# A change to a kernel

A Trainium2 kernel in raw Bass. Each change is traced through the code before it is run; then its result is given, and at the end why.

## The inputs

From the reference program:

~~~python
D_MODEL = 1024
BATCH = 1
SEQ = 256
DEPTH = 2
DEC_BATCH = 8
DEC_SEQ = 8
PAST_LEN = 2048
PAGE_SIZE = 128
PLE_DIM = 256
W_POOL = 512
POOL_WINDOWS = (2, 4, 8, 16)
N_POOL_GROUPS = 4
POOL_GROUP = W_POOL // N_POOL_GROUPS
POOL_BUF = max(POOL_WINDOWS) - 1
W_SCONV = 512
SCONV_K = 3
W_CCONV = 512
CCONV_K = 31
D_FF = 2816
N_BRANCH = 3
IN_COLS = W_POOL + 3 * W_SCONV + 2 * W_CCONV + N_BRANCH * D_MODEL
EPS = 1e-6
kernel_name = "hybrid_pool_shortconv_conformer_decoder_step"
~~~

The reference program's inputs, by name, type and shape:

~~~text
x_prompt: float32 [1, 256, 1024]
x_sample: float32 [8, 8, 1024]
p_prompt: float32 [2, 1, 256, 256]
p_sample: float32 [2, 8, 8, 256]
state_pool: float32 [2, 8, 15, 512]
state_sconv: float32 [2, 8, 2, 512]
state_cconv: float32 [2, 8, 30, 512]
g_f1_pre: float32 [2, 1024]
w_f1_gate: float32 [2, 1024, 2816]
w_f1_up: float32 [2, 1024, 2816]
w_f1_down: float32 [2, 2816, 1024]
g_f1_post: float32 [2, 1024]
g_mix_pre: float32 [2, 1024]
w_in: float32 [2, 1024, 6144]
pool_w: float32 [2, 4, 128, 128]
pool_scale: float32 [2, 512]
w_pool_out: float32 [2, 512, 1024]
sc_conv: float32 [2, 3, 512]
w_sc_out: float32 [2, 512, 1024]
cf_conv: float32 [2, 31, 512]
cf_conv_b: float32 [2, 512]
cf_ln_g: float32 [2, 512]
cf_ln_b: float32 [2, 512]
w_cf_out: float32 [2, 512, 1024]
w_o: float32 [2, 1024, 1024]
g_mix_post: float32 [2, 1024]
g_f2_pre: float32 [2, 1024]
w_f2_gate: float32 [2, 1024, 2816]
w_f2_up: float32 [2, 1024, 2816]
w_f2_down: float32 [2, 2816, 1024]
g_f2_post: float32 [2, 1024]
g_ple_pre: float32 [2, 1024]
w_ple_gate: float32 [2, 1024, 1024]
w_ple_proj: float32 [2, 256, 1024]
g_ple_post: float32 [2, 1024]
g_final: float32 [1024]
~~~

## The kernel

This version passes the check below. Parts that the changes do not touch are left out, as marked.

~~~python
from contextlib import ExitStack
import concourse.bass as bass
from concourse import mybir
F32 = mybir.dt.float32
F32R = mybir.dt.float32r
ALU = mybir.AluOpType
ACT = mybir.ActivationFunctionType
P = 128
DEPTH = 2
D = 1024
DFF = 2816
W = 512
PLE = 256
SEQ, NSEQ, SLEN = 256, 8, 8
T = SEQ + NSEQ * SLEN
TPAD = 384
DT, FT, WT, PT = D // P, DFF // P, W // P, PLE // P
# ... lines 18 to 22 left out
PHASES = [("f1_up", FT // 2, DT), ("f1_dn", DT // 2, FT // 2),
# ... lines 24 to 27 left out
          ("pg", 2, DT)]
# ... lines 29 to 34 left out
_MOVED = [("f1_up", 4 * PAIRS["f1_up"]), ("glu", 8), ("short", 8), ("pool", 4), ("bgate", 4),
          ("gate0", 8), ("out0", 8), ("gate1", 6), ("poolw", 4), ("gate1b", 2), ("out1", 8),
          ("gate2", 8), ("out2", 8), ("f2_up", 4 * PAIRS["f2_up"]), ("pg", 8)]
MOVED0 = {n: sum(k for _, k in _MOVED[:i]) for i, (n, _) in enumerate(_MOVED)}
NMOVED = sum(k for _, k in _MOVED)
_SQ = [("post1", DT), ("pre1", DT), ("ln", WT), ("post2", DT), ("pre2", DT),
       ("post3", DT), ("pre3", DT), ("post4", DT), ("pre4", DT)]
# ... lines 42 to 49 left out
SIG0 = {"f1": 0, "glu": FT, "gate0": FT + WT, "gate1": FT + WT + DT, "gate2": FT + WT + 2 * DT,
        "f2": FT + WT + 3 * DT, "pg": 2 * FT + WT + 3 * DT}
# ... lines 52 to 70 left out
def trunk(nc, x, par, side, early, w_proj, g_rows, streams, y, states):
    with ExitStack() as ctx:
        def sb(name, cols, dt=F32, where=ctx):
            return where.enter_context(nc.sbuf_tensor(name, [P, *cols], dt))
# ... lines 75 to 89 left out
        ssq = sb("ssq", [TPAD])
# ... lines 91 to 94 left out
        ones = ones_r[:, :].bitcast(F32)
# ... lines 96 to 112 left out
        bg = sb("bg", [WT, T])
# ... lines 114 to 120 left out
        gate = sb("gate", [DT, T])
        ps = ctx.enter_context(nc.psum_tensor("ps", [P, 8, 512], F32))
        STATB = 7
        bc = ps[:, STATB, 64:64 + T]
# ... lines 125 to 130 left out
        mixer_raw = gate[:, :, :].rearrange("p k t -> p (k t)")[:, 0:MIXER_W]
# ... lines 132 to 136 left out
        early_raw = bg[:, :, :].rearrange("p k t -> p (k t)")[:, 0:EARLY_W]
        proj_raw = gate[:, :, :].rearrange("p k t -> p (k t)")[:, EARLY * T:EARLY * T + PROJ]
        second_raw = [t[:, :, :].rearrange("p k t -> p (k t)")[:, 0:2 * HALF["f1_up"]].rearrange("p (h n) -> p h n", h=2)
                      for t in (gate, f)]
# ... lines 141 to 161 left out
        squared = sem("squared")
        f_out = sem("f_out")
        summed = sem("summed")
# ... lines 165 to 242 left out
        SPREAD = ("post1", "post2", "post3", "pre3", "post4")
        WIDE = (None, "pre1", "ln", "pre2")
        PIECE = [slice(c * 2 * P, (c + 1) * 2 * P) for c in range(4)]
# ... lines 246 to 250 left out
        def v_sq(L, name, m):
            return L * NSQ + (m + 1 if name is None else DT + SQ0[name] + m + 1)
# ... lines 253 to 286 left out
        CHASE_SQ = [bg[:, i, :] for i in range(WT)] + [cc[:, i, :] for i in range(WT)]
        cbuf_flat = cbuf[:, :, :].rearrange("p k w -> p (k w)")
        abuf_flat = abuf[:, :, :].rearrange("p k w -> p (k w)")
        HT = [cbuf_flat[:, i * CW:(i + 1) * CW] for i in range(4)] + [abuf_flat[:, 0:CW]]
        HT_ORDER, HT_BANK = (0, 1, 4, 2, 3), {0: 1, 1: 2, 4: 4, 2: 5, 3: 6}
        QT_BANK = (4, 5, 0, 1, 6)
        G_ROW = [hist[:, (2 if c is None else c) * CW:(3 if c is None else c + 1) * CW] for _, c in CHUNKS]
        HG = [bg[:, :, :].rearrange("p k t -> p (k t)")[:, 0:CW], cc[:, :, :].rearrange("p k t -> p (k t)")[:, 0:CW]]
        SQ_OUT = win[:, :, :].rearrange("p k w -> p (k w)")[:, 0:CW]
        SQ_OUT_DVE = cc[:, :, :].rearrange("p k t -> p (k t)")[:, CW:2 * CW]
        LAST = DEPTH - 1
        acc, fold = pmf[:, 0:len(CHUNKS)], meanw
        sbuf_flat = sbuf[:, :, :].rearrange("p k w -> p (k w)")
        H_TAIL, Q_TAIL = [sbuf_flat[:, n * CW:(n + 1) * CW].rearrange("p (m a t) -> p m a t", m=4, a=2) for n in range(2)]
        LAST_SQ = bg[:, :, :].rearrange("p k t -> p (k t)")[:, CW:CW + TPAD]
        def tokens_of(t, tail, m, chunk):
            b, c = CHUNKS[chunk]
            if c is None:
                return tail[:, m, :, :].rearrange("p a t -> p (a t)")
            return t[:, 4 * c + m, b * P:(b + 1) * P]
        POOL_X = (0, 2, 4, 6)
        win_flat = win[:, :, :].rearrange("p k w -> p (k w)")
# ... lines 309 to 314 stand in the diff
            def load_x(c, k0, k1):
                cols = slice(DT + k0 * T if k0 else 0, DT + k1 * T)
                sp.dma_start(h_all[:, cols], x[:, cols]).then_inc(x_in[c], 16)
            def load_first(c, half, n):
                src = streams["f1_up"][half // 2, :, :].rearrange("p (h n) -> p h n", h=2)
                at = half % 2
                sp.dma_start(raw[:, half:half + n, PIECE[c]], src[:, at:at + n, PIECE[c]]).then_inc(first_raw_in[c, half], 16)
            def load_second(s):
                src = streams["f1_up"][2 + s, :, :].rearrange("p (h n) -> p h n", h=2)
                sp.dma_start(second_raw[s], src).then_inc(second_in[s], 16)
            def load_pair(L, ph, pair):
                src = streams[ph]
                for s in range(2):
                    sp.wait_ge(w_lo, L * NHALF + 4 * (PAIR0[ph] + pair) + 2 * s + 2)
                    row = (L * PAIRS[ph] + pair) * 2 + s
                    sp.dma_start(raw[:, 2 * s:2 * s + 2, 0:HALF[ph]],
                                 src[bass.ds(row, 1), :, :].rearrange("a p (h n) -> (a p) h n", h=2)
                                 ).then_inc(raw_in[s], 16)
            load_x(0, 0, 1)
            load_first(0, 0, 1)
# ... lines 335 to 342 left out
            sp.dma_start(pars[:, 0:FIRST_G], par[:, 0:FIRST_G]).then_inc(pars_in, 16)
            sp.dma_start(pars[:, COUNTS:NPAR], par[:, COUNTS:NPAR]).then_inc(pars_in, 16)
# ... lines 345 to 358 left out
                    if ph == "wo":
                        sp.wait_ge(moved, v_moved(L, "out1", DT - 1))
                        sp.dma_start(early_raw, w_proj[bass.ds(L, 1), :, MIXER_W:MIXER_W + EARLY_W].rearrange("a p n -> (a p) n")).then_inc(early_proj_in, 16)
                    if ph == "f2_dn":
                        sp.wait_ge(moved, v_moved(L, "out2", DT - 1))
                        sp.dma_start(proj_raw, w_proj[bass.ds(L, 1), :, MIXER_W + EARLY_W:].rearrange("a p n -> (a p) n")).then_inc(proj_in, 16)
                        sp.wait_ge(kept_back, L + 1)
                    if n > 2:
                        with sp.Fori(0 if ph != "f1_up" else 1 if L else 2, n) as i:
                            load_pair(L, ph, i)
                    else:
                        for i in range(n):
                            load_pair(L, ph, i)
                if L + 1 < DEPTH:
                    load_pair(L + 1, "f1_up", 0)
            sp.wait_ge(stored, 16 * (DEPTH + 1))
            sp.dma_start(hist[:, 0:3 * CW], g_rows).then_inc(rows_in, 16)
            for n, i in enumerate((2, 3, 4)):
                sp.wait_ge(y_dve, n + 1)
                sp.dma_start(y[:, i * CW:(i + 1) * CW], HT[i]).then_inc(stored, 16)
# ... lines 379 to 385 stand in the diff
                pe.matmul(out, whi, rhs_hi, start=start, stop=False, skip_group_check=True)
                pe.matmul(out, whi, rhs_lo, start=False, stop=False, skip_group_check=True)
                return pe.matmul(out, wlo, rhs_hi, start=False, stop=stop, skip_group_check=True)
            def wait_half(L, ph, pair, j):
                pe.wait_ge(w_lo, v_half(L, ph, pair, j) + 4)
            def pair_of_x(L, ph, pair, moved0, between={}, stat=None, banks_free=False, xl=None, inside={}):
                for j in range(4):
                    wait_half(L, ph, pair, j)
                    if j < 3 and banks_free:
                        pass
                    else:
                        pe.wait_ge(moved, moved0 + j - 4)
                    for k in range(DT):
                        if xl is not None and j == 0:
                            pe.wait_ge(x_ready, xl + k + 1)
                        if (j, k) in inside:
                            inside[j, k](L, stat)
                        mm = products(ps[:, j, 0:T], j, k * P, x_hi[:, k, :], x_lo[:, k, :], k == 0, k == DT - 1)
                    mm.then_inc(halves_done, 1)
                    if j in between:
                        between[j](L, stat)
            def first_pair(L, ph, xl, new_hi):
# ... lines 408 to 413 left out
                def with_hi(j, k):
                    w = slice(k * P, (k + 1) * P)
                    out = ps[:, FIRST_BANKS[j], 0:T]
                    pe.matmul(out, w_hi_sb[:, j, w], x_hi[:, k, :], start=k == 0, stop=False, skip_group_check=True)
                    pe.matmul(out, w_lo_sb[:, j, w], x_hi[:, k, :], start=False, stop=False, skip_group_check=True)
                def with_lo(j, k):
                    return pe.matmul(ps[:, FIRST_BANKS[j], 0:T], w_hi_sb[:, j, k * P:(k + 1) * P], x_lo[:, k, :],
                                     start=False, stop=k == DT - 1, skip_group_check=True)
# ... lines 422 to 438 left out
                if ph == "pg":
                    pe.wait_ge(proj_act, (L + 1) * PROJ_ACT)
                for k in range(DT):
                    if ph == "pg" and k == 5:
                        if L == LAST:
# ... lines 444 to 448 left out
            def warm(n):
                for _ in range(n):
                    pe.matmul(ps[:, 0, 0:P], ones[:, :], ones[:, :], start=True, stop=True)
# ... lines 452 to 455 left out
                    mm = pe.transpose(ps[:, HT_BANK[i], m * P:(m + 1) * P], tokens_of(h, H_TAIL, m, i), ident[:, :])
                mm.then_inc(turned, 1)
            def turn_rest_of_h(L, _):
                pe.wait_ge(moved, v_moved(L, "pg", 2))
                for i in HT_ORDER[2:]:
                    turn_h(i)
            def turn_q(i, m):
                mm = pe.transpose(ps[:, QT_BANK[i], m * P:(m + 1) * P], tokens_of(f, Q_TAIL, m, i), ident[:, :])
                if m == 3:
                    mm.then_inc(q_turned, 1)
            def keep_warm(n, cols=T):
                for _ in range(n):
                    pe.matmul(ps[:, FIRST_BANKS[2], 0:cols], pw_hi[:, 0:P], p_hi[:, 0:cols], start=True, stop=True)
            def sums(L, name):
                n = WT if name == "ln" else DT
                tailed = name in TAILED
                pe.wait_ge(summed, v_sq(L, name, n - 1))
                for t in range(3):
                    mm = pe.matmul(ps[:, STATB, t:t + 1], ssq[:, t * P:(t + 1) * P], ones[:, 0:1], start=t == 0,
# ... lines 475 to 481 stand in the diff
                        mm = pe.matmul(ps[0:n, STATB, t:t + 1], sq[:, 1, t * P:t * P + n], ones[:, 0:1], start=False,
                                       stop=True, skip_group_check=True)
                mm.then_inc(stat_full, 1)
            def wide_sums(L, name):
                if name == "pre1":
                    pe.wait_ge(summed, v_sq(L, name, DT - 1))
                    pe.matmul(bc, ones, ssq[:, 0:T], start=True, stop=True).then_inc(stat_full, 1)
                    return
                pe.wait_ge(sum_split, v_sum(L, name))
                pe.matmul(bc, ones_r[:, :], sum_hi, start=True, stop=False)
                pe.matmul(bc, ones_r[:, :], sum_lo, start=False, stop=True).then_inc(stat_full, 1)
            def spread(L, name):
                pe.wait_ge(rinv_ready, v_stat(L, name))
                for t in range(3):
                    mm = pe.transpose(ps[:, STATB, 64 + t * P:64 + (t + 1) * P], rinv[:, t:t + 1].broadcast_to([P, P]),
                                      ident[:, :])
                mm.then_inc(bc_full, 1)
            def project(L, q, parts=range(3 * PT)):
                whi, wlo, at = ((mixer_hi, mixer_lo, q) if q < MIXER else
                                (early_hi, early_lo, q - MIXER) if q < EARLY else (proj_hi, proj_lo, q - EARLY))
                out = ps[:, PROJ_BANKS[q], 0:T]
                for i in parts:
# ... lines 504 to 506 left out
                    mm = pe.matmul(out, (wlo if term == 2 else whi)[:, c:c + P], pl if term == 1 else ph,
                                   start=i == 0, stop=i == 3 * PT - 1, skip_group_check=True)
# ... lines 509 to 533 left out
            def very_first_pair():
                def with_hi(j, k):
# ... lines 536 to 539 left out
                    pe.matmul(out, whi, x_hi[:, k, :], start=k == 0, stop=False, skip_group_check=True)
                    pe.matmul(out, whi, x_lo[:, k, :], start=False, stop=False, skip_group_check=True)
                def with_lo(j, k):
                    return pe.matmul(ps[:, FIRST_BANKS[j], 0:T], w_lo_sb[:, j, k * P:(k + 1) * P], x_hi[:, k, :],
                                     start=False, stop=k == DT - 1, skip_group_check=True)
# ... lines 545 to 563 left out
            def last_post4():
                L = LAST
# ... lines 566 to 570 left out
                pe.wait_ge(moved, v_moved(L, "pg", 5))
# ... lines 572 to 577 left out
                for t in range(3):
                    pe.matmul(ps[:, STATB, t:t + 1], ssq[:, t * P:(t + 1) * P], ones[:, 0:1], start=t == 0, stop=False, skip_group_check=True)
                pe.wait_ge(squared, v_sq(L, "post4", DT - 1))
                for t in range(3):
                    mm = pe.matmul(ps[:, STATB, t:t + 1], LAST_SQ[:, t * P:(t + 1) * P], ones[:, 0:1], start=False, stop=True, skip_group_check=True)
# ... lines 583 to 587 left out
            def last_sums():
                pe.wait_ge(root_ready, v_stat(LAST, "post4"))
                pe.wait_ge(fold_ready, 2)
                pe.wait_ge(moved, v_moved(LAST, "pg", DT - 1))
                for i, (b, c) in enumerate(CHUNKS):
# ... lines 593 to 596 left out
                    mm = pe.matmul(ps[:, STATB, b:b + 1], (fold if c is None else ident)[:, :], acc[:, i:i + 1],
                                   start=i == 0, stop=i >= 2, skip_group_check=True)
# ... lines 599 to 602 left out
            for L in range(DEPTH):
# ... lines 604 to 674 left out
                project(L, MIXER)
                spread(L, "post2")
                for q in range(MIXER + 1, EARLY):
                    project(L, q)
                first_pair(L, "f2_up", v_x(L, "b2", -1), (1, L, "b2"))
                pe.wait_ge(early_dve, L + 1)
                pe.wait_ge(early_act, (L + 1) * (EARLY - MIXER - 1))
                pair_of_x(L, "f2_up", 1, v_moved(L, "f2_up", 4), stat="pre2", banks_free=True, inside={(0, 7): wide_sums})
                with pe.Fori(2, PAIRS["f2_up"]) as i:
                    pair_of_x(L, "f2_up", i, v_moved(L, "f2_up", 4 * i))
                down(L, "f2_dn", v_moved(L, "f2_up", 4 * PAIRS["f2_up"] - 3), 1, 2)
                sums(L, "post3")
                pe.wait_ge(proj_split, L + 1)
                project(L, EARLY, range(4))
                spread(L, "post3")
                project(L, EARLY, range(4, 3 * PT))
                for q in range(EARLY + 1, DT):
                    project(L, q)
                pe.wait_ge(proj_act, L * PROJ_ACT + 1)
# ... lines 694 to 700 stand in the diff
                    keep_warm(WARM_X, T // 2)
            last_post4()
            last_sums()
        @block.scalar
        def _(act):
            def split(L, ph, pair, j):
                src = raw[:, j, :]
                if second_pair(L, ph, pair):
                    src = second_raw[j // 2][:, j % 2, :]
                if j % 2 == 0:
                    if second_pair(L, ph, pair):
                        act.wait_ge(second_in[j // 2], 16)
                    else:
                        act.wait_ge(raw_in[j // 2], (L * NPAIR + PAIR0[ph] + pair - 1) * 16)
                act.wait_ge(halves_done, v_half(L, ph, pair, j))
                n = HALF[ph]
                act.activation(w_hi_sb[:, j, 0:n], src[:, 0:n], ACT.Copy).then_inc(w_hi, 1)
            def square(src, L, name, m, par):
                act.wait_ge(summed, v_sq(L, name, m - 2))
                act.activation(sq[:, par, :], src, ACT.Square).then_inc(squared, 1)
            def finish_root(L, name):
# ... lines 722 to 725 left out
                act.activation(root[:, :], ps[:, STATB, 0:3], ACT.Sqrt, bias=e, scale=twice / width).then_inc(root_ready, 1)
# ... lines 727 to 733 left out
            def output(src, L, name, m, par, gain):
                square(src, L, name, m, par)
# ... lines 736 to 738 left out
            def last_output(src, L, name, m, par, gain, nxt):
                square(src, L, name, m, par)
                act.activation(f[:, m, :], src, ACT.Copy, scale=cur[:, COL[gain] + m:COL[gain] + m + 1]).then_inc(f_out, 1)
                finish_root(L, name)
                split(*nxt, 3)
            def keep_product(L, q):
                act.wait_ge(proj_done, L * DT + q + 1)
                act.activation(gate[:, q, :], ps[:, PROJ_BANKS[q], 0:T], ACT.Copy).then_inc(early_act if q < EARLY else proj_act, 1)
# ... lines 747 to 751 left out
            def chase(L, n, pre, gain):
# ... lines 753 to 758 left out
                for m in range(1, DT + 1):
# ... lines 760 to 773 left out
                    act.activation(CHASE_SQ[m - 1], h[:, m - 1, :], ACT.Square).then_inc(squared, 1)
# ... lines 775 to 782 left out
            def keep_turned(n):
                i = HT_ORDER[n]
                act.wait_ge(turned, n + 1)
                act.activation(HT[i], ps[:, HT_BANK[i], :], ACT.Copy).then_inc(h_kept, 1)
            def gain(L, q):
                c = COL["g_ple_post"] + q
                act.activation(f[:, q, :], gate[:, q, :], ACT.Copy, scale=cur[:, c:c + 1]).then_inc(gained, 1)
            def keep_norm(L, pre, ph):
                n = 2 if ph == "pg" else 3
                for j in range(2 if pre is None and L == 0 else 0, n):
                    split(L, ph, 1, j)
                if ph == "pg" and L == LAST:
                    keep_turned(0)
                    keep_turned(1)
# ... lines 797 to 800 left out
                for j in range(n, 3 if ph == "pg" else 4):
# ... lines 802 to 805 left out
            def up_step(L, ph, nxt, pair, prev_pair, split_from=0):
                for j in range(4):
                    if j >= split_from:
                        split(L, nxt, pair, j)
                    if j % 2 == 1:
                        sigmoid(sg[:, j // 2, :], ga[:, j // 2, :], L, ph, 4 * prev_pair + j - 1)
            def down_step(L, ph, nxt, pair, prev_pair, name, gain, last=False):
                for j in range(4):
                    if j >= 2:
                        act.wait_ge(halves_done, v_half(L, ph, prev_pair, j) + 4)
                        if j == 3 and last:
                            last_output(ps[:, 1, 0:T], L, name, DT - 1, 1, gain, (L, nxt, pair))
                            break
                        output(ps[:, j % 2, 0:T], L, name, 2 * prev_pair + j % 2, j % 2, gain)
                    split(L, nxt, pair, j)
# ... lines 821 to 853 left out
            def gates(L, ph, group, name, m0, nxt, pair):
                for j in range(4):
                    split(L, nxt, pair, j)
                    sigmoid(gate[:, m0 + j, :], ga[:, j % 2, :], L, group, j)
# ... lines 858 to 861 left out
            def first_split(c, j):
                half = j if (c, j) in first_raw_in else j // 2 * 2
                act.wait_ge(first_raw_in[c, half], 16)
                cols, signal = PIECE[c], first_hi if c < 3 else w_hi
                act.activation(w_hi_sb[:, j, cols], raw[:, j, cols], ACT.Copy).then_inc(signal, 1)
            def first_square(m):
                if m >= 2:
                    act.wait_ge(summed, m - 1)
                act.activation(sq[:, m % 2, :], h[:, m, :], ACT.Square).then_inc(squared, 1)
# ... lines 871 to 895 left out
            for L in range(DEPTH):
                tap_of_3 = iter(range(1, CK))
                nxt_layer = (L + 1, "f1_up", 0) if L + 1 < DEPTH else None
# ... lines 899 to 903 left out
                for pair in range(2):
                    nxt = [("glu", 1), ("short", 0)][pair]
                    for j in range(4):
                        if pair:
                            split(L, nxt[0], nxt[1], j)
# ... lines 909 to 911 left out
                for nxt in (("short", 1), ("pool", 0), ("bgate", 0), ("gate0", 0)):
                    for j in range(4):
                        split(L, *nxt, j)
                        product3(L)
                gates(L, "gate0", "gate0", "gate0", 0, "gate0", 1)
                for j in range(4):
                    split(L, "out0", 0, j)
                    sigmoid(gate[:, 4 + j, :], ga[:, j % 2, :], L, "gate0", 4 + j)
# ... lines 920 to 923 left out
                for j in range(4):
                    split(L, "gate1", 1, j)
                    sigmoid(gate[:, j, :], ga[:, j % 2, :], L, "gate1", j)
                    product3(L)
                for j in range(4):
                    split(L, "out1", 0, j)
                    sigmoid(gate[:, 4 + j, :], ga[:, j % 2, :], L, *(("gate1", 4 + j) if j < 2 else ("gate1b", j - 2)))
# ... lines 931 to 937 left out
                for j in range(4):
                    split(L, "gate2", 1, j)
                    if j < 2:
                        for t in (2 * j, 2 * j + 1):
                            act.wait_ge(ln_step, L * 3 * WT + t + 1)
                            square(cc[:, t, :], L, "ln", t, t % 2)
                    sigmoid(gate[:, j, :], ga[:, j % 2, :], L, "gate2", j)
# ... lines 945 to 953 left out
                for j in range(4):
                    split(L, "out2", 0, j)
                    sigmoid(gate[:, 4 + j, :], ga[:, j % 2, :], L, "gate2", 4 + j)
# ... lines 957 to 965 left out
                        act.activation(x_hi[:, m, :], f[:, m, :], ACT.Copy).then_inc(xhi_ready, 1)
                act.preload_act_table(ACT.Sqrt)
                split(L, "wo", 0, 3)
                for pair, nxt in ((0, ("wo", 1)), (1, ("f2_up", 0))):
                    for j in range(4):
                        if (pair, j) == (0, 1):
                            act.wait_ge(early_proj_in, L * 16 + 16)
                            act.activation(early_hi, early_raw, ACT.Copy).then_inc(early_proj_hi, 1)
                        act.wait_ge(halves_done, v_half(L, "wo", pair, j) + 4)
                        if pair == 1 and j == 3:
                            last_output(ps[:, 3, 0:T], L, "post2", DT - 1, 1, "g_mix_post", (L, "f2_up", 0))
                            break
                        output(ps[:, j, 0:T], L, "post2", 4 * pair + j, j % 2, "g_mix_post")
                        split(L, *nxt, j)
                chase(L, 1, "pre2", "g_f2_pre")
                keep_norm(L, "pre2", "f2_up")
                act.wait_ge(staged, L * 6 + 6)
                act.dma_start(states[bass.ds(L, 1), :, :].rearrange("a p n -> (a p) n"), hist[:, :]).then_inc(stored, 16)
                ffn(L, "f2_up", "f2_dn", "pg", "post3", "g_f2_post")
# ... lines 985 to 1004 stand in the diff
                    gain(L, DT - 1)
                finish_root(L, "post4")
                if nxt_layer:
                    split(*nxt_layer, 3)
                if nxt_layer:
                    chase(L, 3, "pre4", "g_next")
            for i in range(len(CHUNKS) - 1):
                act.wait_ge(h_new, i + 1)
                if i:
                    act.wait_ge(chunk_sq, i)
                act.activation(SQ_OUT, HT[i], ACT.Square, accum_out=acc[:, i:i + 1]).then_inc(chunk_sq, 1)
            finish_root(DEPTH, None)
            act.wait_ge(rinv_ready, v_stat(DEPTH, None))
            for i in range(2):
                act.wait_ge(hg_ready, i + 1)
                b = CHUNKS[i][0]
                act.activation(HG[i], HG[i], ACT.Copy, scale=rinv[:, b:b + 1]).then_inc(y_act, 1)
            for i in range(2):
                act.wait_ge(y_act, i + 1)
                act.dma_start(y[:, i * CW:(i + 1) * CW], HG[i]).then_inc(stored, 16)
            act.wait_ge(stored, 16 * (DEPTH + 1 + len(CHUNKS)))
        @block.vector
        def _(dve):
            def split(L, ph, pair, j):
                src = raw[:, j, :]
                if second_pair(L, ph, pair):
                    src = second_raw[j // 2][:, j % 2, :]
                dve.wait_ge(w_hi, v_half(L, ph, pair, j))
# ... lines 1033 to 1039 stand in the diff
                ends = name in TAILED and isinstance(m, int) and m == DT - 2
                if first:
# ... lines 1042 to 1048 stand in the diff
                dve.wait_ge(sum_part, v_sum(L, name))
                dve.tensor_tensor(sum_lo, ssq[:, 0:T], sum_hi.bitcast(F32), ALU.subtract).then_inc(sum_split, 1)
            def invert(L, name):
                dve.wait_ge(root_ready, v_stat(L, name))
                dve.reciprocal(rinv[:, :], root[:, :]).then_inc(rinv_ready, 1)
            def invert_all(L, name):
                dve.wait_ge(root_ready, v_stat(L, name))
                row = (pmf if name == "ln" else rb)[:, :]
                dve.reciprocal(row, row).then_inc(rinv_ready, 1)
            def keep_product(L, q):
                dve.wait_ge(proj_done, L * DT + q + 1)
                dve.tensor_copy(gate[:, q, :], ps[:, PROJ_BANKS[q], 0:T]).then_inc(early_dve, 1)
            def ple_h(i, scaled_step):
                c = COL["g_ple_post"] + i
                dve.scalar_tensor_tensor(h[:, i, :], scaled_step, cur[:, c:c + 1], h[:, i, :], ALU.mult, ALU.add).then_inc(h_ready, 1)
            def boundary(L, n, b, post, pre, gain, nxt):
                g = COL[gain]
                before = L * 4 * DT + n * DT
                steps = [ps[:, b, 0:T] for b in STEP_BANKS[n]]
                def step(i):
                    if i >= len(steps):
                        dve.wait_ge(h_ready, before + i - len(steps) + 1)
                    dve.tensor_tensor(steps[i % len(steps)], (f if n < 3 else gate)[:, i, :], bc, ALU.mult).then_inc(step_t, 1)
                def new_h(i):
                    dve.wait_ge(step_t, before + i + 1)
                    if n < 3:
                        dve.tensor_tensor(h[:, i, :], h[:, i, :], steps[i % len(steps)], ALU.add).then_inc(h_ready, 1)
                    else:
                        ple_h(i, steps[i % len(steps)])
                def x_low(m):
                    if m == 0:
                        dve.wait_ge(x0_hi, L * 4 + n + 1)
                    else:
                        dve.wait_ge(xhi_ready, v_xhi(L, b, m))
                    dve.scalar_tensor_tensor(x_lo[:, m, :], h[:, m, :], cur[:, g + m:g + m + 1],
# ... lines 1084 to 1095 stand in the diff
                if n == 1:
                    dve.wait_ge(early_dve, L + 1)
                step(0)
                new_h(0)
                dve.wait_ge(h_ready, before + 1)
                dve.tensor_scalar(x_hi[:, 0, :], h[:, 0, :], cur[:, g:g + 1], None, ALU.mult).then_inc(x0_hi, 1)
                step(1)
                new_h(1)
                for i in range(2, DT):
                    step(i)
                    new_h(i)
                    if i - 1 not in POOL_X:
                        x_low(i - 1)
                x_low(DT - 1)
                split(*nxt, 3)
                if n == 2:
                    for m in range(5, DT):
                        dve.wait_ge(squared, v_sq(L, pre, m))
                        if m > 5:
                            dve.wait_ge(summed, v_sq(L, pre, m - 2))
                        dve.tensor_tensor(ssq[:, 0:T], CHASE_SQ[4] if m == 5 else ssq[:, 0:T], CHASE_SQ[m], ALU.add
                                          ).then_inc(summed, 5 if m == 5 else 1)
                    dve.wait_ge(summed, v_sq(L, pre, DT - 2))
                    dve.wait_ge(pool_sq, 3 * L + 3)
                    dve.tensor_tensor(ssq[:, 0:T], ssq[:, 0:T], CHASE_SQ[0], ALU.add).then_inc(summed, 1)
                    split(L, "pg", 1, 0)
                else:
                    for m in range(DT):
                        if m == DT // 2:
                            split(nxt[0], nxt[1], 1, 0)
                        add_square(L, pre, m, None, CHASE_SQ[m])
# ... lines 1127 to 1141 left out
            def up_step(L, ph, which, nxt, pair, prev_pair, banks, split_from=0):
                for j in range(4):
# ... lines 1144 to 1148 left out
                    if j >= split_from:
                        split(L, nxt, pair, j)
            def down_step(L, nxt, pair, prev_pair, name, last=False):
                for j in range(4):
                    if j == 2 or j == 3 and not (last and name in TAILED):
                        add_square(L, name, 2 * prev_pair + j % 2, j % 2)
                    if j < 3 or not last:
                        split(L, nxt, pair, j)
# ... lines 1157 to 1175 left out
            def gate_step(L, ph, group, pair, nxt, sname, m0, banks=range(4), taps=(), short=False):
                for j in range(4):
# ... lines 1178 to 1180 left out
                    split(L, *nxt, j)
# ... lines 1182 to 1186 left out
            def long_taps(L, n):
                for _ in range(n):
# ... lines 1189 to 1193 left out
                    for i in range(2):
# ... lines 1195 to 1197 left out
                        if k == 0:
# ... lines 1199 to 1201 left out
                            dve.tensor_scalar(dst, src, cur[:, c:c + 1], cur[:, b:b + 1], ALU.mult, ALU.add).then_inc(tap, 1)
                        else:
                            dve.wait_ge(tap, L * NTAP + 2 * TAP_AT[k - 1, t] + i + 1)
                            dve.scalar_tensor_tensor(dst, src, cur[:, c:c + 1], before, ALU.mult, ALU.add).then_inc(tap, 1)
            NC3 = (2 * SK + 1) * WT
            def short_conv(L, t):
                dve.wait_ge(cv_ready, L * WT + t + 1)
                for k in range(SK):
                    c = COL["sc_conv"] + k * WT + t
                    for i in range(2):
# ... lines 1212 to 1217 left out
                        else:
                            dve.wait_ge(c3, L * NC3 + 2 * SK * t + 2 * (k - 1) + i + 1)
                            dve.scalar_tensor_tensor(dst, src, cur[:, c:c + 1], before, ALU.mult, ALU.add).then_inc(c3, 1)
            def short_gate(L, t):
                dve.wait_ge(c3, L * NC3 + 2 * SK * (t + 1))
                dve.wait_ge(moved, v_moved(L, "bgate", t))
                dve.tensor_tensor(f[:, t, :], f[:, t, :], bg[:, t, :], ALU.mult).then_inc(c3, 1)
            dve.memset(ssq[:, T:TPAD], 0.0).then_inc(w_lo, 4)
            dve.memset(ones[:, :], 1.0).then_inc(moved, 4)
# ... lines 1227 to 1229 left out
            def first_split(c, j):
                cols, signal = PIECE[c], first_lo if c < 3 else w_lo
# ... lines 1232 to 1235 left out
                dve.tensor_tensor(w_lo_sb[:, j, cols], raw[:, j, cols], w_hi_sb[:, j, cols].bitcast(F32),
# ... lines 1237 to 1246 left out
            for c in (1, 2, 3):
# ... lines 1248 to 1251 left out
                if c < 3:
                    add_square(0, None, 2 * c - 2, 0)
                    add_square(0, None, 2 * c - 1, 1)
            split(0, "f1_up", 1, 0)
            add_square(0, None, 4, 0)
            add_square(0, None, 5, 1)
            split(0, "f1_up", 1, 1)
            add_square(0, None, 6, 0)
            add_square(0, None, 7, 1)
            split_sum(0, None)
            dve.wait_ge(pars_in, 32)
            for L in range(DEPTH):
                todo = iter(TAPS)
                nxt_layer = (L + 1, "f1_up", 0) if L + 1 < DEPTH else None
# ... lines 1266 to 1272 left out
                for n, (ph, pair, nxt) in enumerate([("glu", 0, ("glu", 1)), ("glu", 1, ("short", 0)),
                                                     ("short", 0, ("short", 1)), ("short", 1, ("pool", 0))]):
                    for j in range(4):
# ... lines 1276 to 1279 left out
                        if n or j >= 3:
                            split(L, *nxt, j)
# ... lines 1282 to 1290 left out
                for j in range(4):
                    dve.wait_ge(halves_done, v_half(L, "bgate", 0, j) + 4)
                    move(bg[:, j, :], j)
# ... lines 1294 to 1299 left out
                for j in range(4):
                    dve.wait_ge(halves_done, v_half(L, "out0", 0, j) + 4)
                    for m in (2 * j, 2 * j + 1):
                        dve.wait_ge(sig, v_sig(L, "gate0", m))
                        dve.tensor_tensor(f[:, m, :], ps[:, m % 4, 0:T], gate[:, m, :], ALU.mult).then_inc(moved, 1)
# ... lines 1305 to 1319 left out
                def add_branch(b, nxt, xlo):
                    for j in range(4):
# ... lines 1322 to 1325 left out
                        for m in (2 * j, 2 * j + 1):
                            dve.wait_ge(sig, v_sig(L, f"gate{b}", m))
# ... lines 1328 to 1330 left out
                            dve.tensor_tensor(gb[:, m % 2, :], ps[:, m % 4, 0:T], gate[:, m, :], ALU.mult).then_inc(moved, 1)
# ... lines 1332 to 1334 left out
                        split(L, *nxt, j)
# ... lines 1336 to 1342 left out
                for j in range(4):
# ... lines 1344 to 1349 left out
                    if j < 2:
                        add_square(L, "ln", 2 * j, 0)
                        add_square(L, "ln", 2 * j + 1, 1)
# ... lines 1353 to 1357 left out
                for t in range(WT):
                    dve.wait_ge(ln_sig, L * WT + t + 1)
                    g, b = COL["cf_ln_g"] + t, COL["cf_ln_b"] + t
                    dve.tensor_scalar(cc[:, t, :], cc[:, t, :], cur[:, g:g + 1], cur[:, b:b + 1], ALU.mult, ALU.add).then_inc(ln_step, 1)
# ... lines 1362 to 1374 left out
                for pair, nxt in ((0, ("wo", 1)), (1, ("f2_up", 0))):
                    for j in range(4):
                        if pair == 0 or j < 3:
                            add_square(L, "post2", 4 * pair + j, j % 2)
                            split(L, *nxt, j)
                        if (pair, j) == (0, 1):
                            dve.wait_ge(early_proj_hi, L + 1)
                            dve.tensor_tensor(early_lo, early_raw, early_hi.bitcast(F32), ALU.subtract).then_inc(early_proj_split, 1)
                boundary(L, 1, "b2", "post2", "pre2", "g_f2_pre", (L, "f2_up", 0))
                keep_norm(L, 2, "pre2", "f2_up")
                ffn(L, "f2_up", "f2_dn", "pg", 1, "post3")
                boundary(L, 2, "b3", "post3", "pre3", "g_ple_pre", (L, "pg", 0))
                keep_norm(L, 3, "pre3", "pg")
                def embed(m):
                    dve.wait_ge(sig, v_sig(L, "pg", m))
                    dve.tensor_tensor(gate[:, m, :], gate[:, m, :], sg[:, m % RING3, :], ALU.mult).then_inc(ple_out, 1)
                dve.wait_ge(kept_back, L + 1)
                for m in range(DT):
                    pair, j = divmod(m, 4)
                    dve.wait_ge(halves_done, v_half(L, "pg", pair, j) + 4)
                    if m >= 2:
                        dve.wait_ge(sig, v_sig(L, "pg", m - 2))
                    move(ga[:, m % 2, :], (FIRST_BANKS if pair == 0 else range(4))[j])
                    if 1 <= m <= 4:
# ... lines 1399 to 1417 stand in the diff
                    dve.tensor_tensor(sq[:, 1, :], gate[:, DT - 1, :], gate[:, DT - 1, :], ALU.mult).then_inc(squared, 1)
                if nxt_layer:
                    boundary(L, 3, "b4", "post4", "pre4", "g_next", nxt_layer)
            invert(LAST, "post4")
            dve.wait_ge(rinv_ready, v_stat(LAST, "post4"))
            dve.wait_ge(h_kept, 5)
            for i, (b, c) in enumerate(CHUNKS):
                dve.wait_ge(q_turned, i + 1)
                dve.scalar_tensor_tensor(HT[i], ps[:, QT_BANK[i], :], rinv[:, b:b + 1], HT[i], ALU.mult, ALU.add).then_inc(h_new, 1)
            dve.wait_ge(h_new, len(CHUNKS))
            dve.scalar_tensor_tensor(SQ_OUT_DVE, HT[4], 1.0, HT[4], ALU.mult, ALU.mult, accum_out=acc[:, 4:5]).then_inc(last_chunk_sq, 1)
            invert(DEPTH, None)
            dve.wait_ge(rinv_ready, v_stat(DEPTH, None))
            dve.wait_ge(rows_in, 16)
            for i in (2, 3, 4):
                b = CHUNKS[i][0]
                dve.scalar_tensor_tensor(HT[i], HT[i], rinv[:, b:b + 1], G_ROW[i], ALU.mult, ALU.mult).then_inc(y_dve, 1)
        @block.gpsimd
        def _(pool):
# ... lines 1437 to 1453 left out
            def boundary_x(L, n):
# ... lines 1455 to 1459 left out
                if n == 2:
                    for i in (1, 2, 3):
                        wait_alone(squared, v_sq(L, "pre3", i))
                        if i > 1:
                            wait_alone(pool_sq, 3 * L + i - 1)
                        pool.tensor_tensor(CHASE_SQ[0], CHASE_SQ[0], CHASE_SQ[i], ALU.add).then_inc(pool_sq, 1)
# ... lines 1466 to 1468 left out
            def add3(L, n=1):
                for _ in range(n):
# ... lines 1471 to 1476 left out
                    pool.tensor_tensor(cc[:, 3, :], cc[:, 3, :], sg[:, k % RING3, :], ALU.add).then_inc(tap3, 1)
            def pooling(L, g):
# ... lines 1479 to 1482 left out
                for k in range(g + 1):
                    a, d = 2 * (1 << k) - 1, 1 << k
                    dst = win[:, k % 2, :]
                    pool.tensor_tensor(dst[:, a:wide], src[:, a:wide], src[:, a - d:wide - d], ALU.add).then_inc(pstep, 1)
# ... lines 1487 to 1520 left out
            for L in range(DEPTH):
# ... lines 1522 to 1574 left out
                def add_branch(b):
                    for m in range(DT):
# ... lines 1577 to 1579 left out
                        pool.tensor_tensor(f[:, m, :], f[:, m, :], gb[:, m % 2, :], ALU.add).then_inc(added, 1)
                for t in range(1, WT):
# ... lines 1582 to 1586 left out
                    pool.tensor_tensor(pmf[:, :], cc[:, 0, :] if t == 1 else pmf[:, :], cc[:, t, :], ALU.add).then_inc(ln_sum, 1)
# ... lines 1588 to 1597 left out
                pool.tensor_copy(gate[:, 0:MIXER, :], raw[:, 0:MIXER, KEPT]).then_inc(kept_back, 1)
# ... lines 1599 to 1604 left out
            wait_alone(h_ready, LAST * 4 * DT + 3 * DT)
# ... lines 1606 to 1610 left out
            for a in (0, P // 2):
                pool.tensor_tensor(fold[:, a:a + P // 2], ident[:, 0:P // 2], ident[:, P // 2:P], ALU.add).then_inc(fold_ready, 1)
# ... lines 1613 to 1616 left out
def _tiles(w, rows, cols):
    w = w.reshape(*w.shape[:-2], rows, P, cols, P)
# ... lines 1619 to 1624 left out
def _layout(i):
# ... lines 1626 to 1638 left out
    gate = lambda n: z[:, 6 * WT + n * DT:6 * WT + (n + 1) * DT]
    st["glu"], st["short"] = _slots(pairs(blk(4), blk(5))), _slots(pairs(blk(1), blk(3)))
    st["pool"], st["bgate"] = _slots(blk(0)), _slots(blk(2))
    for n, (b, w) in enumerate(((1, "w_sc_out"), (0, "w_pool_out"), (2, "w_cf_out"))):
        st[f"gate{n}"] = _slots(gate(b))
# ... lines 1644 to 1647 left out
    st["pg"] = _slots(_tiles(i["w_ple_gate"], DT, DT).swapaxes(1, 2))
    proj = _tiles(i["w_ple_proj"], PT, DT).transpose(0, 3, 2, 1, 4).reshape(DEPTH, P, -1)
    def cols(a):
        return a.reshape(-1, P).T
    nxt = np.concatenate([i["g_f1_pre"][1:], i["g_final"][None]])
    blocks = []
    for l in range(DEPTH):
        src = dict({n: i[n][l] for n, _ in _COLS if n != "g_next"}, g_next=nxt[l])
        blocks += [cols(src[n]) for n, _ in _COLS]
# ... lines 1657 to 1661 left out
    par = np.concatenate(blocks, 1)
# ... lines 1663 to 1665 left out
    x = np.concatenate([cols(i["g_f1_pre"][0]), feature_major(i["x_prompt"], i["x_sample"], DT)], 1)
# ... lines 1667 to 1678 left out
    arrays = dict(g_rows=rows, x=x, par=par, side=side, early=np.concatenate([p, pw], 2), proj=proj, **{f"w_{k}": v for k, v in st.items()})
# ... lines 1680 to 1710 left out
~~~

## The check

Each version is built for the chip and then run in the instruction-level simulator with its race detector on. The run must end, and the outputs must be finite and agree with the reference within bounds. A version can fail by a data race, a semaphore race, a deadlock, NaN or inf, wrong values, a read of memory that it has not written, or a refusal by the build. The simulator fills memory that was never written with NaN and refuses most reads of bytes that still belong to an earlier tile.

## Change 1, to the kernel above

~~~diff
--- before.py
+++ after.py
@@ -309,6 +309,7 @@
         SCALED_H = {0: pmf[:, :], 2: pmf[:, :], 4: win_flat[:, 0:T], 6: win_flat[:, T:2 * T]}
         def v_pool_x(L, n, m):
             return (L * 4 + n) * len(POOL_X) + POOL_X.index(m) + 1
+        POST4_ALONE = (5, 6)
         TAILED = ("post1", "post2", "post3", "post4")
         @block.sync
         def _(sp):
@@ -379,7 +380,7 @@
             sp.wait_ge(stored, 16 * (DEPTH + 1 + len(CHUNKS)))
         @block.tensor
         def _(pe):
-            WARM_SIG, WARM_ROOT, WARM_X = 6, 3, 9
+            WARM_ROOT, WARM_X = 3, 9
             WARM_FIRST = 9
             def products(out, w, n, rhs_hi, rhs_lo, start, stop):
                 whi, wlo = w_hi_sb[:, w, n:n + P], w_lo_sb[:, w, n:n + P]
@@ -475,7 +476,12 @@
                                    stop=not tailed, skip_group_check=True)
                 if tailed:
                     if name == "post4":
-                        keep_warm(WARM_ROOT)
+                        for m in POST4_ALONE:
+                            pe.wait_ge(squared, v_sq(L, name, m))
+                            for t in range(3):
+                                n = min(P, T - t * P)
+                                pe.matmul(ps[0:n, STATB, t:t + 1], bg[:, m - POST4_ALONE[0], t * P:t * P + n], ones[:, 0:1],
+                                          start=False, stop=False, skip_group_check=True)
                     pe.wait_ge(squared, v_sq(L, name, n - 1))
                     for t in range(3):
                         n = min(P, T - t * P)
@@ -694,7 +700,6 @@
                 first_pair(L, "pg", v_x(L, "b3", -1), (2, L, "b3"))
                 pair_of_x(L, "pg", 1, v_moved(L, "pg", 4), stat="pre3", banks_free=True, inside={(0, 1): spread, (2, 0): turn_rest_of_h} if L == LAST else {(0, 1): spread})
                 if L < LAST:
-                    keep_warm(WARM_SIG)
                     sums(L, "post4")
                     keep_warm(WARM_ROOT)
                     spread(L, "post4")
@@ -985,20 +990,24 @@
                 chase(L, 2, "pre3", "g_ple_pre")
                 keep_norm(L, "pre3", "pg")
                 for m in range(DT):
-                    if m == 2:
+                    if m == (1 if nxt_layer else 2):
                         split(L, "pg", 1, 3)
+                    if nxt_layer and m in (5, DT - 1):
+                        split(*nxt_layer, 0 if m == 5 else 2)
                     sigmoid(sg[:, m % RING3, :], ga[:, m % 2, :], L, "pg", m)
                     for q in ((m - 1,) if m < 4 else (m - 1, m) if m == 4 else (m,) if m < DT - 1 else ()):
                         if q >= 0:
                             act.wait_ge(ple_out, L * DT + q + 1)
-                            square(gate[:, q, :], L, "post4", q, q % 2)
+                            if nxt_layer and q in POST4_ALONE:
+                                act.activation(bg[:, q - POST4_ALONE[0], :], gate[:, q, :], ACT.Square).then_inc(squared, 1)
+                            else:
+                                square(gate[:, q, :], L, "post4", q, q % 2)
                             if L == LAST:
                                 gain(L, q)
-                    if 4 <= m < DT - 1:
-                        if nxt_layer:
-                            split(*nxt_layer, m - 4)
-                        else:
-                            keep_turned(m - 2)
+                    if nxt_layer and m == 5:
+                        split(*nxt_layer, 1)
+                    if L == LAST and 4 <= m < DT - 1:
+                        keep_turned(m - 2)
                 act.preload_act_table(ACT.Sqrt)
                 if L == LAST:
                     act.wait_ge(ple_out, L * DT + DT)
@@ -1033,7 +1042,7 @@
                 n = HALF[ph]
                 dve.tensor_tensor(w_lo_sb[:, j, 0:n], src[:, 0:n], w_hi_sb[:, j, 0:n].bitcast(F32),
                                   ALU.subtract).then_inc(w_lo, 1)
-            def add_square(L, name, m, par, src=None):
+            def add_square(L, name, m, par, src=None, more=0):
                 dve.wait_ge(squared, v_sq(L, name, m))
                 first = isinstance(m, int) and m == 0
                 src = sq[:, par, :] if src is None else src
@@ -1042,7 +1051,7 @@
                     dve.tensor_copy(ssq[:, 0:T], src).then_inc(summed, 1)
                 else:
                     dve.wait_ge(summed, v_sq(L, name, m - 1))
-                    dve.tensor_tensor(ssq[:, 0:T], ssq[:, 0:T], src, ALU.add).then_inc(summed, 2 if ends else 1)
+                    dve.tensor_tensor(ssq[:, 0:T], ssq[:, 0:T], src, ALU.add).then_inc(summed, 2 if ends else 1 + more)
             def split_sum(L, name):
                 dve.wait_ge(summed, v_sq(L, name, (WT if name == "ln" else DT) - 1))
                 dve.tensor_copy(sum_hi, ssq[:, 0:T]).then_inc(sum_part, 1)
@@ -1084,12 +1093,10 @@
                                              x_hi[:, m, :].bitcast(F32), ALU.mult, ALU.subtract
                                              ).then_inc(x_ready, 2 if m - 1 in POOL_X else 1)
                 if n == 3:
-                    split(*nxt, 1)
+                    split(*nxt, 2)
                 invert(L, post)
                 if n == 1:
                     keep_product(L, MIXER)
-                if n == 3:
-                    split(*nxt, 2)
                 dve.wait_ge(bc_full, v_bc(L, post))
                 if n < 3:
                     dve.wait_ge(f_out, v_f(L, n, DT - 1))
@@ -1399,19 +1406,25 @@
                         embed(m - 1)
                     if 2 <= m <= 4:
                         add_square(L, "post4", m - 2, m % 2)
-                    if m >= 4:
+                    if nxt_layer and m == 5:
+                        add_square(L, "post4", 3, 1)
+                        add_square(L, "post4", 4, 0, more=3)
+                    if m >= 4 and L == LAST:
                         add_square(L, "post4", m - 1, (m - 1) % 2)
-                        if L == LAST and m == DT - 1:
+                        if m == DT - 1:
                             dve.wait_ge(summed, v_sq(L, "post4", m))
                             dve.tensor_copy(ssq[:, T:TPAD], ssq[:, 2 * P:T]).then_inc(tail_summed, 1)
+                    if m >= 4:
                         embed(m)
-                    if m in (1, 3):
-                        split(L, "pg", 1, 2 if m == 1 else 3)
-                    if m == 5 and nxt_layer:
-                        split(*nxt_layer, 0)
+                    if m == 1:
+                        split(L, "pg", 1, 2)
+                    if m == (2 if nxt_layer else 3):
+                        split(L, "pg", 1, 3)
+                    if m in (5, 6) and nxt_layer:
+                        split(*nxt_layer, m - 5)
                 dve.wait_ge(ple_out, L * DT + DT)
-                dve.wait_ge(summed, v_sq(L, "post4", DT - 3))
                 if L == LAST:
+                    dve.wait_ge(summed, v_sq(L, "post4", DT - 3))
                     dve.tensor_tensor(LAST_SQ[:, 0:T], gate[:, DT - 1, :], gate[:, DT - 1, :], ALU.mult)
                     dve.tensor_tensor(LAST_SQ[:, T:TPAD], gate[:, DT - 1, 2 * P:T], gate[:, DT - 1, 2 * P:T], ALU.mult).then_inc(squared, 1)
                 else:
~~~

### Trace

1. The hunks, in order.
 - A tuple `POST4_ALONE = (5, 6)` is added.
 - `WARM_SIG` goes, with the warm matmuls before `sums(L, "post4")`.
 - `sums`: for post4, `keep_warm(WARM_ROOT)` is replaced by two waits on `squared` and six matmuls reading `bg[:, 0, :]` and `bg[:, 1, :]` into bank `STATB`.
 - Scalar pg loop: with a next layer, pg half 3 is split at m=1, next-layer halves 0 and 1 at m=5, half 2 at m=7. Squares 5 and 6 go to `bg`.
 - `add_square` gains `more`.
 - `boundary` n=3: `split(*nxt, 1)` becomes `split(*nxt, 2)`, and the later split 2 goes.
 - Vector pg loop: for L=0, squares 3 and 4 are added at m=5 (the second with `more=3`), squares 5 and 6 are no longer added, and the splits move. The wait on `summed` before the last square is kept only for `LAST`.

2. Count of `summed` in layer 0, post4. Squares 0, 1 and 2 are added at m=2, 3 and 4, +1 each. At m=5 square 3 gives +1 and square 4 gives `1 + more` = 4. The total is 3 + 1 + 4 = 8, which is `v_sq(L, "post4", 7)`. The old total was 6 + 2 = 8, with `ends` at m=6. Later counts keep their base. Scalar `square` for q=4 waits for `v_sq(2)`, reached at Vector m=4. Closed.

3. Order of splits, layer 0. Scalar: pg half 3 (m=1), next 0 and 1 (m=5), next 2 (m=7), next 3 after `finish_root`. Vector: pg half 2 (m=1), pg half 3 (m=2), next 0 (m=5), next 1 (m=6), next 2 in `boundary`, next 3 at its end. Both are ascending, each once. Could Scalar m=5 block on raw data? `load_pair` for the next layer waits on `w_lo` of pg pair 1, whose last increment comes at Vector m=2. It does not block. Vector at m=6 needs `w_hi` of next 1, issued after square 5, which needs `ple_out` of `embed(5)`, issued at Vector m=5. Closed.

4. Are the `bg` buffers free? They are `CHASE_SQ[0]` and `CHASE_SQ[1]`, read by GpSimd and Vector for pre3. Vector waits `pool_sq, 3 * L + 3` and reads `CHASE_SQ[0]` in `boundary` n=2, well before `embed(5)`. Scalar's write waits on the `ple_out` of that `embed`, with Vector a strict FIFO by the Trainium skill's PSUM page. The next chase overwrites them only after `finish_root`, itself behind `stat_full` from these matmuls. Closed as far as the printed lines go.

5. Semaphore `squared` has increments from Scalar (5, 6) and Vector (7). Could Vector's increment for 7 arrive before Scalar's for 6, letting PE's `v_sq(6)` pass early? Vector waits `ple_out` of `embed(7)`, which waits the sigmoid of 7. Scalar issues that sigmoid after squares 5 and 6 in its strict FIFO queue. The order therefore goes through `sig`. As for `sq[:, 1, :]`, its last earlier reader is `add_square(3)`, and `add_square(4)` waited for that read's `summed`. Closed.

6. Operands of the new matmuls: `bg[:, m - 5, t*P : t*P+n]` has n = 128, 128, 64 over T = 320, so it is in bounds. It is fp32 against `ones[:, 0:1]`, like the existing `sq` form. The output partitions are 0:n. With `start=False` they add onto columns opened by the `ssq` matmuls. Legal.

7. The local name `n` in `sums`. The function begins `n = WT if name == "ln" else DT`, so n = 8 for post4. `pe.wait_ge(summed, v_sq(L, name, n - 1))` uses 8 correctly. The inserted loop then executes `n = min(P, T - t * P)` in the same function scope: 128, 128, 64 for m=5, and the same for m=6. After it n = 64. The following unchanged line is `pe.wait_ge(squared, v_sq(L, name, n - 1))`. Which value does it now ask for?

8. `v_sq(L, name, m)` = `L * NSQ + DT + SQ0[name] + m + 1`. Reading `SQ0` as the running start within `_SQ` (its line is left out), post4 has 8+8+4+8+8+8+8 = 52. At L=0 the intended value is 8 + 52 + 8 = 68. The value now is 8 + 52 + 63 + 1 = 124, or 56 more than intended, whatever `SQ0` is. In the code before the change, `n` was reassigned only in the final loop, after this wait, so the wait used 8.

9. Can 56 more increments of `squared` arrive while PE stands there? After square 7, the next squares are those of pre4 in `chase(L, 3, ...)`. They come after Scalar's `finish_root(L, "post4")`, which reads `ps[:, STATB, 0:3]`. The stat total is signalled by `mm.then_inc(stat_full, 1)`, placed after the blocked wait. The Vector queue goes to `boundary` n=3 and stops in `invert(L, post)`, which waits `root_ready` from that same root. Even the eight pre4 squares would reach only 76. Post1 squares of the next layer need PE matmuls, which are queued behind the wait. No engine can supply the count. The new waits for m=5 and m=6 themselves pass, because `squared` reaches 66 and 67.

10. Is that path taken? `if L < LAST:` calls `sums(L, "post4")` for L=0 in a static Python loop, so it is met once on every schedule. For `LAST`, `last_post4` is separate and does not use this function. Post1, post2 and post3 skip the inner loop, so n stays 8 for them and the run reaches the pg phase of layer 0 normally.

11. The remaining places: for `LAST`, Vector still adds each square before `embed(m)` and splits pg half 3 at m=3, with Scalar at m=2. Its m=7 tail copy and `summed` wait are kept. Nothing fails earlier there.

12. Weighing: counts, split order, reuse of `bg` and the order of `squared` all close. The shadowed `n` does not: PE waits for `squared` at 124 where at most 68 can arrive, and Scalar and Vector wait on PE. This is certain on every schedule, in layer 0. The forecast is a hang.

Verdict before the run: it deadlocks (chance of passing: 2 in 100).

### Result

The version deadlocked.

~~~text
DeadlockException: Deadlock detected!
simulate(): machine quiescent with 60 timeline(s) still parked — deadlock:
  core 0 I-10575: parked on SemWait { wait: SyncWait { sync_type: semaphore, id: 132, ant_name: Some("root_ready"), wait_mode: sem_ge_imm, wait_value: Some(9), wait_reg: None }, receive_overhead_ns: 7 }
  core 0 I-12666: parked on SemWait { wait: SyncWait { sync_type: semaphore, id: 158, ant_name: Some("gh_ready"), wait_mode: sem_ge_imm, wait_value: Some(13), wait_reg: None }, receive_overhead_ns: 8 }
  core 0 I-13252: parked on SemWait { wait: SyncWait { sync_type: semaphore, id: 125, ant_name: Some("w_lo"), wait_mode: sem_ge_reg, wait_value: None, wait_reg: Some("SP_tmp_307") }, receive_overhead_ns: 0 }
[cut]
~~~

## Why change 1 failed

Another version passed the same check. Against the failing version:

~~~diff
--- before.py
+++ after.py
@@ -479,8 +479,8 @@
                         for m in POST4_ALONE:
                             pe.wait_ge(squared, v_sq(L, name, m))
                             for t in range(3):
-                                n = min(P, T - t * P)
-                                pe.matmul(ps[0:n, STATB, t:t + 1], bg[:, m - POST4_ALONE[0], t * P:t * P + n], ones[:, 0:1],
+                                cols = min(P, T - t * P)
+                                pe.matmul(ps[0:cols, STATB, t:t + 1], bg[:, m - POST4_ALONE[0], t * P:t * P + cols], ones[:, 0:1],
                                           start=False, stop=False, skip_group_check=True)
                     pe.wait_ge(squared, v_sq(L, name, n - 1))
                     for t in range(3):
~~~

In `sums`, `n` starts as 8 for post4. The added loop over `POST4_ALONE` reassigns it with `n = min(P, T - t * P)`, so it leaves as 320 - 256 = 64. The next line, `pe.wait_ge(squared, v_sq(L, name, n - 1))`, then asks for 8 + 52 + 64 = 124 instead of 8 + 52 + 8 = 68 in layer 0, taking `SQ0` as the running start of `_SQ`.

Later squares need work behind this wait, so TensorE never signals `stat_full`. Scalar does not finish the root, and Vector stays in `invert(L, post)`. The message shows `root_ready` awaited at 9. Post4 is the ninth statistic if `v_stat`, which is not printed, counts the opening one and then `_SQ` in order, so this is likely that wait. The printed part names no `squared` wait.

The repair renames the inner variable to `cols` and leaves `n` at 8, which cures the fault. The last loop still assigns `n`, but only after the wait, as in the original kernel. The deciding rule is Python's own: a name rebound inside a loop body keeps its last value for the rest of the function. A chip would hang too, since the built instruction carries the same unreachable count.

The trace in hindsight. Step 7 found the rebinding, and steps 8 and 9 turned it into a wait that nothing can meet. The recount agrees: 52 before post4, 68 wanted, 124 asked, 76 with the pre4 squares. Step 8 rested on the left-out `SQ0`, step 9 on the left-out wait in `finish_root`, and step 4 partly on left-out lines. The passing version has the same `more=3`, split order, `bg` reuse and shared `squared` semaphore, so its pass settles those doubts for the checker; the chip was not run.

To carry over. When a loop is inserted ahead of existing code in one Python function, check every name it assigns against later reads, above all in wait values; here a width named `n` replaced a tile count.
